# A change to a kernel

A Trainium2 kernel in raw Bass. Each change is traced through the code before it is run; then its result is given, and at the end why.

## The inputs

From the reference program:

~~~python
D_MODEL = 1024
BATCH = 1
SEQ = 128
DEPTH = 1
DEC_BATCH = 1
DEC_SEQ = 128
PAST_LEN = 128
GRID_W = 64
D_S5 = 768
S5_H = 16
N_S5_GROUPS = D_S5 // S5_H
S5_STATE = 64
D_FNET = D_MODEL - D_S5
N_FNET_GROUPS = 4
FNET_GW = D_FNET // N_FNET_GROUPS
N_EXPERTS = 32
TOP_K = 4
D_FF = D_MODEL
SWIGLU_LIMIT = 7.0
SWIGLU_ALPHA = 1.702
RMS_EPS = 1e-6
DT_MIN = 1e-3
DT_MAX = 1e-1
POS_TEMP = 10000.0
kernel_name = 'hymba_s5_fnet_moe_diffusion_step'
_drawn_inputs = setup_inputs
def setup_inputs(seed: int = 0) -> dict:
    key = jax.random.key(seed)
    ks = jax.random.split(key, 32)
    f32 = jnp.float32
    def nrm(k, shape, scale):
        return scale * jax.random.normal(k, shape, f32)
    G, P, H, E, D = N_S5_GROUPS, S5_STATE, S5_H, N_EXPERTS, D_MODEL
    lam_im = jnp.broadcast_to(jnp.pi * jnp.arange(P, dtype=f32), (DEPTH, 2, G, P)) + nrm(ks[7], (DEPTH, 2, G, P), 0.01)
    return {
        'x_prompt': nrm(ks[0], (BATCH, SEQ, D), 1.0),
        'x_sample': nrm(ks[1], (DEC_BATCH, DEC_SEQ, D), 1.0),
        'c': nrm(ks[2], (DEC_BATCH, D), 1.0),
        'state_s5_re': nrm(ks[3], (DEC_BATCH, DEPTH, 2, G, P), 0.3),
        'state_s5_im': nrm(ks[4], (DEC_BATCH, DEPTH, 2, G, P), 0.3),
        'c_ctx': nrm(ks[5], (D,), 1.0),
        'w_ada': nrm(ks[6], (DEPTH, D, 6 * D), D ** -0.5),
        'b_ada': nrm(ks[8], (DEPTH, 6 * D), 0.01),
        'norm1_g': 1.0 + nrm(ks[9], (DEPTH, D), 0.02),
        'w_in': nrm(ks[10], (DEPTH, D, D), D ** -0.5),
        's5_lam_re': -0.5 + nrm(ks[11], (DEPTH, 2, G, P), 0.01),
        's5_lam_im': lam_im,
        's5_log_dt': jax.random.uniform(ks[12], (DEPTH, 2, G), f32, math.log(DT_MIN), math.log(DT_MAX)),
        's5_b_re': nrm(ks[13], (DEPTH, 2, G, P, H), (2 * H) ** -0.5),
        's5_b_im': nrm(ks[14], (DEPTH, 2, G, P, H), (2 * H) ** -0.5),
        's5_c_re': nrm(ks[15], (DEPTH, 2, G, H, P), (2 * P) ** -0.5),
        's5_c_im': nrm(ks[16], (DEPTH, 2, G, H, P), (2 * P) ** -0.5),
        's5_d': nrm(ks[17], (DEPTH, D_S5), 1.0),
        's5_w_glu': nrm(ks[18], (DEPTH, D_S5, D_S5), D_S5 ** -0.5),
        'w_fnet': nrm(ks[19], (DEPTH, N_FNET_GROUPS, FNET_GW, FNET_GW), FNET_GW ** -0.5),
        'w_out': nrm(ks[20], (DEPTH, D, D), D ** -0.5),
        'norm2_g': 1.0 + nrm(ks[21], (DEPTH, D), 0.02),
        'w_router': nrm(ks[22], (DEPTH, D, E), D ** -0.5),
        'b_router': nrm(ks[23], (DEPTH, E), 0.01),
        'w_gate': nrm(ks[24], (DEPTH, E, D, D_FF), D ** -0.5),
        'b_gate': nrm(ks[25], (DEPTH, E, D_FF), 0.01),
        'w_up': nrm(ks[26], (DEPTH, E, D, D_FF), D ** -0.5),
        'b_up': nrm(ks[27], (DEPTH, E, D_FF), 0.01),
        'w_down': nrm(ks[28], (DEPTH, E, D_FF, D), D_FF ** -0.5),
        'b_down': nrm(ks[29], (DEPTH, E, D), 0.01),
        'norm_f_g': 1.0 + nrm(ks[30], (D,), 0.02),
    }
def setup_inputs(seed=0):
    import zlib
    import numpy as np
    out = dict(_drawn_inputs(seed))
    spreads = {}
    factors = {'s5_lam_re': 3.835,
     'b_router': 3.139,
     'b_gate': 8.0,
     'b_up': 8.0,
     'b_down': 8.0,
     'norm_f_g': 2.764}
    for name, (base, spread) in spreads.items():
        noise = np.random.default_rng([zlib.crc32(name.encode()), seed]).standard_normal(out[name].shape)
        drawn = base * np.exp(spread * noise) if base else spread * noise
        out[name] = __import__('jax').numpy.asarray(drawn.astype(out[name].dtype))
    for name, factor in factors.items():
        out[name] = (out[name] * factor).astype(out[name].dtype)
    return out
~~~

## The kernel

This version passes the check below. Parts that the changes do not touch are left out, as marked.

~~~python
import math
from contextlib import ExitStack
import numpy as np
import concourse.bass as bass
from concourse import mybir
F32 = mybir.dt.float32
BF16 = mybir.dt.bfloat16
I32 = mybir.dt.int32
ALU = mybir.AluOpType
ACT = mybir.ActivationFunctionType
AX = mybir.AxisListType
P = 128
D = 1024
L = 128
KD = D // P
CH = 4
NC = L // CH
G = 48
# ... lines 19 to 27 left out
NRT = NR + 1
HALF = 512
QU = D // 4
MODW = 256
# ... lines 32 to 60 left out
    tt = CH * (r % NC) + r // NC
# ... lines 62 to 76 left out
def position_table():
    t = np.arange(L)
    q = D // 4
# ... lines 80 to 84 left out
    return token_rows(np.zeros((L, D), np.float32), lat)
def token_rows(ctx, lat):
    a = np.stack([ctx, lat]).reshape(2, NC, 2, 2, D)
    return a.transpose(3, 0, 1, 2, 4).reshape(P, 2 * D)
# ... lines 89 to 92 left out
def laid_out(x):
# ... lines 94 to 102 left out
    rows = np.concatenate([x['b_ada'][0].reshape(6, 4, MODW), x['norm1_g'][0].reshape(1, 4, MODW),
# ... lines 104 to 107 left out
    w_ada = x['w_ada'][0].reshape(2, 4, P, 6, D).transpose(3, 0, 2, 1, 4).reshape(6, 2, P, 4 * D)
# ... lines 109 to 111 left out
    down = x['w_down'].reshape(1, NE, 4, P, 2, D).transpose(0, 1, 3, 2, 4, 5).reshape(1, NE, D, D)
    return [("constants", constant_tile(x['w_fnet'])), ("positions", position_table()),
            ("tokens", token_rows(x['x_prompt'][0], x['x_sample'][0])), ("params", params), ("b", bt), ("c", ct),
            ("rows", rows), ("skip", skip.reshape(2, HS, NP * HS)), ("w_ada", w_ada), ("w_in5", by_partition(x['w_in'][0][:, :DS5], KD)),
# ... lines 116 to 120 left out
def build(nc, cst_d, pos_d, x_d, params_d, b_d, c_d, rows_d, skip_d, w_ada, w_in5, w_inf, w_glu, w_out, biases, w_router,
          b_router, w_gate, w_up, w_down, norm_f_g, y_rows, new_re, new_im):
    ctx = ExitStack()
    with ctx:
        BASE = 128 + SCRATCH
        SLOT = 4 * D * 4
        RING = BASE
        A_OFF = RING + 3 * SLOT
# ... lines 129 to 133 left out
        X_OFF = RING + 11 * SLOT
        HT_OFF = X_OFF + 8192
        F_OFF = RING + NSLOT * SLOT
        def at(name, off, shape, dt=F32):
            n = int(np.prod(shape[1:])) * (2 if dt == BF16 else 4)
            assert off + n <= 229344, name
            return nc.alloc_sbuf_tensor_at(name, shape, dt, offset=off)
        ring = [at(f"ring{i}", RING + i * SLOT, [P, 4, D]) for i in range(NSLOT)]
        HOME = (((9, 10), (5, 6), (3, 4)), ((7, 8), (1, 2), (11, 0)))
        pairs = {a: at(f"pair{a}", RING + a * SLOT, [P, KD, D]) for a in (1, 3, 5, 7, 9)}
        spare = at("spare", D_OFF, [P, 4, D])
        spare_c = at("spare_c", C_OFF, [P, 4, D])
# ... lines 146 to 148 left out
        pos = at("pos", B_OFF + 12288, [P, 2, D])
        h_tok = at("h_tok", B_OFF + 12288, [P, 2, D])
# ... lines 151 to 154 left out
        braw = at("braw", B_OFF, [NE, 3, D])
        bias_mid = (at("bias_mid0", B_OFF + 19968, [NE, 2, D], BF16), at("bias_mid1", D_OFF, [NE, 1, D], BF16))
# ... lines 157 to 161 left out
        w5 = at("w5", RING, [P, KD, DS5])
        wfn = at("wfn", RING + KD * DS5 * 4, [P, KD, D - DS5])
        rb = at("rb", RING, [P, 3, D])
        h_mid = at("h_mid", RING + 12288, [P, D])
# ... lines 166 to 168 left out
        wout = at("wout", RING + SLOT, [P, NCT, D])
        wout_f = (at("wout_f0", F_OFF + 8192, [P, D]), at("wout_f1", HT_OFF, [P, D]))
        U = at("U", U_OFF, [P, NP, TC])
        scan_p = at("scan_p", U_OFF + 6144, [P, 2, 2 * G])
        x_tok = at("x_tok", X_OFF, [P, 2, D])
# ... lines 174 to 186 left out
        h2 = at("h2", F_OFF, [P, 2, D])
        Bt = at("Bt", F_OFF + 8192, [P, 2, G, HS])
        bias3 = at("bias3", F_OFF + 8192, [96, 3, D], BF16)
        CO = F_OFF + 8192 + 6144
        cst = at("cst", CO, [P, CW])
        CB = CO + _C["triu"][0] * 4
        otmp = at("otmp", CO + _C["ccbd"][0] * 4, [P, HALF])
        selT = at("selT", CB, [P, 2 * P])
        Xs = at("Xs", CB + 1024, [P, QU])
# ... lines 196 to 199 left out
        MD = CO + CW * 4
        mod = at("mod", MD, [P, 6 * MODW])
        gcl = at("gcl", MD, [P, QU])
        acts = at("acts", MD, [P, QU])
        sgm = at("sgm", MD + 1024, [P, QU])
        upc = at("upc", MD + 2048, [P, QU])
        actT = at("actT", MD + 3072, [P, 2, P])
        ys = at("ys", MD + 4096, [P, QU])
# ... lines 208 to 212 left out
        GA = MD + 6 * MODW * 4
# ... lines 214 to 224 left out
        cnt = at("cnt", GA + 1888, [NE, 8])
        cmp = at("cmp", GA + 1920, [NE, 68])
        tbl = at("tbl", GA + 2208, [1, 168], I32)
        brt_f = at("brt_f", GA + 3008, [1, 68])
        full_rounds = at("full_rounds", GA + 3296, [NE, 8])
        rsm = at("rsm", GA + 3328, [P, 2, 2])
        cs = at("cs", GA + 3584, [P, 46])
        ss = at("ss", GA + 3584 + 192, [P, 8])
        wrt = at("wrt", GA + 3584 + 224, [P, KD, NE])
        gate2 = (at("gate2_ctx", MD + 5 * 1024, [P, QU]), at("gate2_lat", GA + 3584 + 224, [P, QU]))
        g2x = at("g2x", GA, [P, QU])
        slot_w = at("slot_w", GA + 1024, [P, 2])
# ... lines 237 to 243 stand in the diff
        ps = ctx.enter_context(nc.psum_tensor("ps", [P, 8, HALF], F32))
        S = {}
        def sem(name):
            if name not in S:
                S[name] = ctx.enter_context(nc.semaphore(name))
            return S[name]
        N_T = 10
        NB = 5
        STAGES = (("hT", (1, 2)), ("m1T", (7,)), ("hTb", (3, 4)), ("gt0a", (2, 3)), ("m1Tb", (7,)), ("gt0b", (4, 6)), ("su", (5,)),
                  ("gt0c", (2, 3)), ("u0", (0, 1)), ("u1a", (4,)), ("gt1", (2, 3, 6, 2, 3, 6)), ("u1b", (5,)),
                  ("U", (0, 1, 2)), ("loc", (3, 4, 0, 1, 2, 3, 4, 0, 1, 2, 3, 4)), ("m12", (0,)), ("uf", (1,)), ("Z", (2, 3)), ("K", (4, 0, 1, 2)), ("yf", (3,)), ("rb0", (2, 3, 4, 6)), ("rb1", (2, 3, 4, 6)), ("y", (4, 6, 7)),
                  ("zT", (4, 6, 7)), ("glu", (4, 6, 7)), ("fin", (5,)), ("g2", (4,)), ("o", (0, 1, 2)), ("xT0", (5, 6)), ("lg0", (4,)), ("xT1", (5,)),
                  ("o3", (3,)), ("xT2", (6, 4)), ("lg1", (7,)), ("rk", (5,)), ("cu", (7,)), ("tb", (7,)))
        first, bank_of, turn_of, uses = {}, [], [], [0] * 8
        for n_, k_ in STAGES:
            first[n_] = len(bank_of)
            for i_ in range(k_ if isinstance(k_, int) else len(k_)):
                b_ = len(bank_of) % NB if isinstance(k_, int) else k_[i_]
                bank_of.append(b_)
                turn_of.append(uses[b_])
                uses[b_] += 1
        bank_full = sem("bank_full")
        bank_drained = [sem(f"bank_drained{b}") for b in range(8)]
        def bank(stage, i=0):
            return ps[:, bank_of[first[stage] + i], :]
        def claim(pe, stage, i=0):
            n = first[stage] + i
            if turn_of[n]:
                pe.wait_ge(bank_drained[bank_of[n]], turn_of[n])
            return bank(stage, i)
        def filled(eng, stage, i=0):
            eng.wait_ge(bank_full, first[stage] + i + 1)
            return bank(stage, i)
        def drained(ins, stage, i=0):
            ins.then_inc(bank_drained[bank_of[first[stage] + i]], 1)
# ... lines 279 to 287 stand in the diff
        EARLY = (((1, 0), 2), ((1, 1), SPARE), ((0, 0), SPARE_C), ((0, 1), 2), ((2, 0), 2), ((2, 1), 0), ((3, 0), 2), ((3, 1), 0),
                 ((4, 0), 2), ((4, 1), 1), ((5, 0), 0), ((5, 1), 2))
        early_home, early_turn, seen = {}, {}, [0] * 5
        for u_, h_ in EARLY:
            early_home[u_], early_turn[u_] = h_, seen[h_]
            seen[h_] += 1
        early_in = [sem(f"early_in{i}") for i in range(5)]
        early_used = [sem(f"early_used{i}") for i in range(5)]
        def early_tile(unit):
            h = early_home[unit]
            return spare if h == SPARE else spare_c if h == SPARE_C else ring[h]
        def early_wait(eng, unit):
            eng.wait_ge(early_in[early_home[unit]], 16 * (early_turn[unit] + 1))
            return early_tile(unit)
        def mod_bank(j):
            b, col = ((5, 0), (7, 0), (6, 0), (6, 1), (7, 0), (5, 0))[j]
            return ps[:, b, col * MODW:(col + 1) * MODW]
        block = ctx.enter_context(nc.Block())
        def store_tokens(eng, tau):
            eng.dma_start(y_rows[tau], yo[:, tau, :]).then_inc(sem("y_out"), 16)
# ... lines 308 to 330 left out
        def _(sp):
# ... lines 332 to 341 left out
            load(x_tok[:, :, :].rearrange("p t d -> p (t d)"), x_d, "x_in")
# ... lines 343 to 369 left out
            for k in range(2):
                load(wout_f[k][:, :], w_out[:, (NCT + k) * D:(NCT + k + 1) * D], "wout_f_in")
# ... lines 372 to 388 left out
            load(wout[:, :, :].rearrange("p k c -> p (k c)"), w_out[:, 0:NCT * D], "wout_in")
# ... lines 390 to 409 left out
            sp.wait_ge(sem("x2_seeded"), 4)
# ... lines 411 to 437 left out
            sp.wait_ge(unit_used[3], done)
            load_matrix(w_down[0, NE - 2], 0, 2)
            done = rounds_before(NE - 2)
            for m in range(2):
                sp.wait_ge(unit_used[m], done)
                load_matrix(W3[m][0, NE - 1], 1, m)
            sp.wait_ge(unit_used[2], done)
            load_half(w_down[0, NE - 1], 1, 0)
            sp.wait_ge(unit_used[0], rounds_before(NE - 1))
            load(gfs[:, :], norm_f_g, "gainf_in")
            sp.wait_ge(unit_used[3], done)
            for k in range(4):
# ... lines 450 to 456 stand in the diff
            kb, r, g2 = i // 4, i // 2 % 2, i % 2
            at0, rows = g2 * G + 16 * kb, slice(64 * d, 64 * d + 64)
            chunks = b[rows].rearrange("p (c x) -> p c x", x=16)
            return copy(SL[rows, 1:NC + 1, r, at0:at0 + 16], chunks[:, ::-1, :] if d else chunks)
        def uc_out(copy, b, tau, n, jj):
            return copy(uc[:, 24 * n:24 * n + 24, 2 * tau + jj, :],
                        b[64 * jj:64 * jj + 64, 0:384].rearrange("p (g h) -> p g h", h=HS))
        def zt_out(copy, b, kb):
            return copy(zT[:, 2 * kb:2 * kb + 2, :].rearrange("p g (j x) -> p j g x", j=CH),
                        b.rearrange("p (j g x) -> p j g x", j=CH, g=2))
        def one_stream(a, s):
            return a.rearrange("p (a s c) -> p a s c", s=2, c=NC)[:, :, s, :]
        def state_rows(copy, t, d):
            rows = slice(64 * d, 64 * d + 64)
            chunks = slice(NC - 1 - t, NC - 5 - t if t < NC - 4 else None, -1) if d else slice(t, t + 4)
            return copy(SC[rows, :, :, :, :].rearrange("p r g k (s c) -> p (r g k s) c", c=NC)[:, :, chunks],
                        SL[rows, t:t + 4, :, :].rearrange("p t r x -> p (r x) t"))
# ... lines 474 to 478 left out
        def _(pool):
# ... lines 480 to 486 left out
            for g2 in range(2):
                r0 = 64 * g2 + 32
                pool.tensor_tensor(KK[r0:r0 + 16, 0, :, :], KK[r0:r0 + 16, 0, :, :], skip[r0:r0 + 16, :, :], ALU.add)\
# ... lines 490 to 504 left out
            for tau in range(2):
                if tau:
                    pool.wait_ge(sem("h2_ready"), 2)
                    for b_ in range(2):
                        h = slice(b_ * HALF, (b_ + 1) * HALF)
                        pool.wait_ge(sem("x2_ready"), 3 + 2 * b_)
                        pool.tensor_tensor(h_mid[:, h], x_tok[:, tau, h], rb[:, 2, h], ALU.mult).then_inc(sem("hg_ready"), 1)
                else:
                    pool.wait_ge(sem("x2_ready"), 2)
                    pool.tensor_tensor(h_mid[:, :], x_tok[:, tau, :], rb[:, 2, :], ALU.mult).then_inc(sem("hg_ready"), 1)
                    for b_ in range(2):
                        pool.wait_ge(sem("hr_ready"), 2)
                        h = slice(b_ * HALF, (b_ + 1) * HALF)
                        pool.tensor_tensor(by_k(tau, b_), natural(h_mid[:, h]), natural(rb[:, 1, h]), ALU.add)\
                            .then_inc(sem("h2_ready"), 1)
            pool.memset(ys[:, :], 0.0).then_inc(sem("ys_ready"), 1)
            pool.wait_ge(sem("tables"), 1)
            pool.memset(selT[:, :], 0.0).then_inc(sem("selT_ready"), 2)
        @block.tensor
        def _(pe):
# ... lines 525 to 530 left out
            def mod_half(j, b_, ks=range(4)):
                out = mod_bank(j)
                w = early_wait(pe, (j, b_))
                for k in ks:
                    kk = 4 * b_ + k
                    for q in range(4):
                        ins = pe.matmul(out[32 * q:32 * q + 32, :], cs[:, 2 * kk:2 * kk + 32],
                                        w[:, k, q * MODW:(q + 1) * MODW], start=(kk == 0), stop=(kk == 7 and j == 1),
                                        skip_group_check=True)
# ... lines 540 to 548 left out
                for q in range(4):
                    ins = pe.matmul(out[32 * q:32 * q + 32, :], ident[:, 32 * q:32 * q + 32], mod[:, j * MODW:(j + 1) * MODW],
                                    start=False, stop=True, skip_group_check=True)
# ... lines 552 to 582 left out
            def project(n, tau, b, ready):
                for k in range(KD):
# ... lines 585 to 588 left out
                    ins = pe.matmul(b[:, 0:384], hT[:, k, tau * P:(tau + 1) * P], w5[:, k, n * 384:(n + 1) * 384],
                                    start=(k == 0), stop=(n == 1 and k == KD - 1), skip_group_check=True)
# ... lines 591 to 606 left out
            for kk in range(2):
                for q in range(4):
                    k = 2 * q + kk
                    ins = pe.matmul(b[32 * q:32 * q + 32, 0:384], shift_cols[:, 2 * k:2 * k + 32], w5[:, k, 0:384],
                                    start=(kk == 0), stop=(kk == 1), skip_group_check=True)
# ... lines 612 to 616 left out
            for tau in range(2):
                full(pe.matmul(u0[tau][:, 0:384], C("ssel"), shift_u[:, :], start=False, stop=True, skip_group_check=True))
# ... lines 619 to 636 left out
            for kb in range(3):
                for r in range(2):
                    banks = [claim(pe, "loc", 4 * kb + 2 * r + g2) for g2 in range(2)]
                    for n in range(8):
                        k = 8 * kb + n
                        for g2 in range(2):
                            rows = slice(64 * g2, 64 * g2 + 64)
                            o = banks[g2].rearrange("p (c n s) -> p n s c", n=8, s=2)
                            ins = pe.matmul(o[:, n], GT[rows, r, k, :], U[rows, k, :].rearrange("p (s c) -> p s c", c=NC),
# ... lines 646 to 693 left out
            def spread_row(j, stage, col):
                for q in range(4):
                    rows = slice(32 * q, 32 * q + 32)
                    ins = pe.matmul(bank(stage, q)[:, col:col + MODW], C("ssel", rows), mod[rows, j * MODW:(j + 1) * MODW],
                                    start=True, stop=True, skip_group_check=True)
# ... lines 699 to 706 left out
            def project_out(b, tau, dh, ks, last_k):
                for k in ks:
                    w = wout_f[k - NCT] if k >= NCT else wout[:, k, :]
                    ins = pe.matmul(b, ycT[:, k, tau * P:(tau + 1) * P], w[:, dh * HALF:(dh + 1) * HALF],
                                    start=(k == NCT), stop=(k == last_k), skip_group_check=True)
# ... lines 712 to 722 left out
            turn_rows(ps[:, 7, 0:256], 3)
            turn_rows(ps[:, 7, 256:512], 4).then_inc(sem("mT_full"), 1)
# ... lines 725 to 732 left out
            for k in range(KD):
                pe.matmul(ps[0:2, 5, 0:NE], modT2[:, 0, k, :], wrt[:, k, :], start=(k == 0), stop=False, skip_group_check=True)
            pe.matmul(ps[0:2, 5, 0:NE], C("ones", slice(0, 1))[:, 0:2], brt[:, :], start=False, stop=True,
                      skip_group_check=True).then_inc(sem("lgr_full"), 1)
# ... lines 737 to 739 left out
            for kb in range(3):
                b = claim(pe, "y", kb)
                for kk in range(8):
                    k = 8 * kb + kk
                    for g2 in range(2):
                        rows = slice(64 * g2, 64 * g2 + 64)
                        ins = pe.matmul(b[rows, kk * 64:(kk + 1) * 64], U[rows, k, :], T[rows, :, k, :],
                                        start=(kk == 0), stop=False, skip_group_check=True)
            pe.wait_ge(sem("lgr_ready"), 2)
            pe.matmul(ps[:, 5, 256:256 + NE + 2], C("ssel", slice(0, 2)), lgr[:, :], start=True, stop=True)\
                .then_inc(sem("lgc_full"), 1)
            pe.wait_ge(sem("states_laid"), NC // 2)
            for kb in range(3):
                b = bank("y", kb)
                for kk in range(8):
                    k = 8 * kb + kk
                    for r in range(2):
                        for g2 in range(2):
                            g = 2 * k + g2
                            ins = pe.matmul(b[64 * g2:64 * g2 + 64, kk * 64:(kk + 1) * 64],
                                            SC[:, r, g2, k, :], ca[:, r, 1:5, g, :],
                                            start=False, stop=(r == 1), skip_group_check=True)
# ... lines 762 to 786 left out
            for st in range(2):
                for q in range(4):
                    one_row = ident[:, 32 * q + st:32 * q + st + 1].broadcast_to([P, 32])
                    ins = pe.matmul(b[32 * q:32 * q + 32, st * QU:(st + 1) * QU], one_row, mod[:, 5 * MODW:6 * MODW],
                                    start=True, stop=True, skip_group_check=True)
            full(ins)
            pe.wait_ge(sem("wout_in"), 16)
            def turn_x2(b, tau, i):
                for n in range(4):
                    kt = 4 * i + n
                    ins = tr(b[:, n * P:(n + 1) * P], x_tok[:, tau, kt * P:(kt + 1) * P])
# ... lines 798 to 824 left out
            pe.matmul(rk[:, 0:NE], C("triu"), gt[:, 0, :], start=True, stop=True, skip_group_check=True)
            pe.matmul(rk[:, NE:2 * NE], C("ones"), gt[:, 0, :], start=False, stop=False, skip_group_check=True)
            pe.matmul(rk[0:NE, 64:65], gt[:, 0, :], C("ones")[:, 0:1], start=False, stop=False, skip_group_check=True)
            x2 = [claim(pe, "xT2", i) for i in range(2)]
            for i in range(2):
                pe.wait_ge(sem("x2_ready"), 4 + i)
                for n in range(2):
                    ins = tr(x2[i][:, n * P:(n + 1) * P], x_tok[:, 1, (4 + 2 * i + n) * P:(5 + 2 * i + n) * P])
# ... lines 833 to 837 left out
            def gather(r):
                pe.wait_ge(sem("sel_ready"), r + 1)
                for tau in range(2):
                    for dq in range(4):
                        ins = pe.matmul(pX[32 * dq:32 * dq + 32, :], sel[:, tau, :],
                                        h2[:, tau, dq * QU:(dq + 1) * QU], start=(tau == 0), stop=(tau == 1),
                                        skip_group_check=True)
# ... lines 845 to 851 left out
            pe.matmul(rk[0:NE, 64:65], gt[:, 1, :], C("ones")[:, 0:1], start=False, stop=True, skip_group_check=True)
            full(pe.matmul(rk[:, NE:2 * NE], C("triu"), gt[:, 1, :], start=False, stop=True, skip_group_check=True))
            pe.wait_ge(sem("h2_ready"), 4)
            gather(0)
            pe.wait_ge(sem("rounds_ready"), 1)
            b = claim(pe, "cu")
            full(pe.matmul(b[0:NE, 0:1], C("triu", slice(0, NE))[:, 0:NE], cnt[:, 1:2], start=True, stop=True))
            turn_x(0)
            pe.wait_ge(sem("cmp_ready"), 1)
            b = claim(pe, "tb")
            pe.matmul(b[0:1, 0:NRT], C("ones", slice(0, NE))[:, 0:1], cmp[:, 0:NRT], start=True, stop=True)
            pe.matmul(b[0:1, NRT:2 * NRT], cnt[:, 1:2], cmp[:, 0:NRT], start=True, stop=True)
            pe.matmul(b[0:1, 2 * NRT + NE:2 * NRT + NE + 1], cnt[:, 1:2], C("ones", slice(0, NE))[:, 0:1], start=True, stop=True)
            full(pe.matmul(b[0:1, 2 * NRT:2 * NRT + NE], cnt[:, 1:2], C("triu", slice(0, NE))[:, 0:NE],
                           start=True, stop=True))
# ... lines 867 to 877 stand in the diff
                pe.wait_ge(sem("selb_ready"), R + 1)
                for m, out in ((0, pG), (1, pU)):
                    if m == 1:
                        pe.wait_ge(sem("selT_ready"), 2 * R + 2)
                    for fq in range(4):
                        pe.matmul(out[32 * fq:32 * fq + 32, :], selb[:, :], bias3[:, m, fq * QU:(fq + 1) * QU],
                                  start=True, stop=False, skip_group_check=True)
                    for k in range(KD):
                        if k == 0:
                            pe.wait_ge(unit_in[turn][m], 16 * pair + 16)
                        for fq in range(4):
                            ins = pe.matmul(out[32 * fq:32 * fq + 32, :], XT[:, k % 2, (k // 2) * 32:(k // 2) * 32 + 32],
                                            tile_of(turn, m, k)[:, fq * QU:(fq + 1) * QU], start=False,
                                            stop=(k == KD - 1), skip_group_check=True)
# ... lines 892 to 898 left out
                for dq in range(4):
                    ins = pe.matmul(pY[32 * dq:32 * dq + 32, :], selb[:, :], bias3[:, 2, dq * QU:(dq + 1) * QU],
                                    start=True, stop=False, skip_group_check=True)
# ... lines 902 to 912 left out
                for k in range(KD):
# ... lines 914 to 917 left out
                    for dq in range(4):
                        ins = pe.matmul(pY[32 * dq:32 * dq + 32, :], actT[:, k % 2, (k // 2) * 32:(k // 2) * 32 + 32],
                                        tile_of(turn, 2, k)[:, dq * QU:(dq + 1) * QU], start=False, stop=(k == KD - 1),
                                        skip_group_check=True)
                    if k % 4 == 3:
                        ins.then_inc(unit_used[2 + k // 4], 1)
            for bb_ in range(8):
                pe.wait_ge(bank_drained[bb_], uses[bb_] - (bb_ == bank_of[first["tb"]]))
            def round_start(e):
                return pe.value_load(tbl[0:1, bass.ds(e + 2 * NRT, 1)], min_val=0, max_val=NR)
            pe.wait_ge(sem("x2_seeded"), 4)
# ... lines 929 to 944 left out
        def _(act):
            def copy_signal(dst, src, stage, i, s):
                drained(act.copy(dst, src), stage, i)
# ... lines 948 to 956 left out
            for tau in range(2):
                act.wait_ge(sem("pos_added"), tau + 1)
                act.activation(h_tok[:, tau, :], x_tok[:, tau, :], ACT.Square, scale=D ** -0.5, accum_out=ss[:, tau:tau + 1])\
                    .then_inc(sem("ss_ready"), 1)
            act.wait_ge(sem("ss_ready"), 2)
            act.activation(ss[:, 4:6], ss[:, 0:2], ACT.Sqrt, bias=EPS).then_inc(sem("rms_ready"), 1)
            act.wait_ge(sem("rs_ready"), 1)
            for tau in range(2):
                act.mul(h_tok[:, tau, :], x_tok[:, tau, :], ss[:, 6 + tau:7 + tau]).then_inc(sem("h_ready"), 1)
            act.wait_ge(sem("powers"), 1)
            act.copy(P4[0:64, :, :, :], Ap[0:64, :, 3::-1, :]).then_inc(sem("P4_ready"), 1)
            act.copy(P4[64:128, :, :, :], Ap[64:128, :, 0:4, :]).then_inc(sem("P4_ready"), 1)
            def turned(stage, cols):
                b = filled(act, stage)[:, 0:256].rearrange("p (k q r) -> p k q r", k=2, q=4)
                drained(act.copy(cols.rearrange("p (q k s) -> p k q s", k=2, s=2), b[:, :, :, 0:2]), stage)
                emptied(act, stage)
            turned("m1T", scale_cols[:, :])
            for k in range(KD):
                b = filled(act, "hT" if k < 4 else "hTb", k // 2 % 2)[:, (k % 2) * 256:(k % 2 + 1) * 256]
                for s in range(2):
                    act.mul(one_stream(hT[:, k, :], s), one_stream(b, s), scale_cols[:, 2 * k + s:2 * k + s + 1]).then_inc(sem("hT_scaled"), 1)
                if k % 2 == 1:
                    act.wait_ge(sem("hT_scaled"), 2 * k + 2)
                    act.sem_inc(bank_drained[bank_of[first["hT" if k < 4 else "hTb"] + k // 2 % 2]], 1)
            act.copy(Aj[0:64, :, :, :], Ap[0:64, :, 1:5, :]).then_inc(sem("tables_laid"), 1)
            act.copy(Aj[64:128, :, :, :], Ap[64:128, :, 4:0:-1, :]).then_inc(sem("tables_laid"), 1)
# ... lines 983 to 986 left out
            act.copy(a4(0, 0), per_stream(Ap[:, 0, 4, :])).then_inc(sem("tables_laid"), 1)
            act.copy(a4(0, 1), per_stream(Ap[:, 0, 4, :])).then_inc(sem("tables_laid"), 1)
            act.copy(a4(1, 0), per_stream(Ap[:, 1, 4, :])).then_inc(sem("tables_laid"), 1)
            act.mul(a4(1, 1), per_stream(Ap[:, 1, 4, :]), -1.0).then_inc(sem("tables_laid"), 1)
            def gt_out(r, stage, i, at):
                b = filled(act, stage, i)
                drained(act.copy(GT[:, r, 4 * at:4 * at + 4, :], b.rearrange("p (k x) -> p k x", x=P)), stage, i)
# ... lines 994 to 998 left out
            fwd, bwd = slice(0, 64), slice(64, 128)
            for x in (0, 2):
                act.copy(bb[fwd, 0, :, x, :], gm[fwd, 0, :, 3, :]).then_inc(sem("bb_laid"), 1)
            for x in (1, 2):
                act.copy(bb[bwd, 0, :, x, :], gm[bwd, 0, :, 0, :]).then_inc(sem("bb_laid"), 1)
# ... lines 1004 to 1008 left out
            act.copy(mod[:, 0:MODW], mod_bank(0)).then_inc(sem("shift_row"), 1)
# ... lines 1010 to 1025 left out
            def uc_halves(n, tau, stage, i):
                b = filled(act, stage, i)
                uc_out(act.copy, b, tau, n, 0).then_inc(sem("uc_ready"), 1)
                drained(uc_out(act.copy, b, tau, n, 1), stage, i)
# ... lines 1030 to 1037 left out
            act.copy(bb[fwd, 1, :, 0, :], gm[fwd, 1, :, 3, :]).then_inc(sem("bb_laid"), 1)
            act.copy(bb[bwd, 1, :, 1, :], gm[bwd, 1, :, 0, :]).then_inc(sem("bb_laid"), 1)
            act.mul(bb[fwd, 1, :, 2, :], gm[fwd, 1, :, 3, :], -1.0).then_inc(sem("bb_laid"), 1)
            act.mul(bb[bwd, 1, :, 2, :], gm[bwd, 1, :, 0, :], -1.0).then_inc(sem("bb_laid"), 1)
# ... lines 1042 to 1047 left out
            for i in range(12):
                loc_out(act.copy, filled(act, "loc", i), i, 0).then_inc(sem("loc_ready_act"), 1)
# ... lines 1050 to 1054 left out
            def lay_states(t, halves=(0, 1)):
                act.wait_ge(sem("state"), t + 3)
                for d in halves:
                    state_rows(act.copy, t, d).then_inc(sem("states_laid"), 1)
# ... lines 1059 to 1061 left out
            for t in range(2):
                ins = act.copy(ufT[:, t, :, :].rearrange("p s (j c) -> p s j c", c=NC),
# ... lines 1064 to 1082 left out
            def spread(stage, j, col):
                src = [filled(act, stage, q) for q in range(4)][3]
                for b0, b1, q in ((2, 4, 0), (4, 5, 2), (6, 7, 3)):
                    act.copy(rb[:, j, q * MODW:(q + b1 - b0) * MODW].rearrange("p (b c) -> p b c", c=MODW),
                             ps[:, b0:b1, col:col + MODW]).then_inc(sem("rb_parts"), 1)
# ... lines 1088 to 1091 left out
            for q in range(4):
                act.sem_inc(bank_drained[bank_of[first["rb0"] + q]], 1)
# ... lines 1094 to 1097 left out
            for q in range(4):
                act.sem_inc(bank_drained[bank_of[first["rb1"] + q]], 1)
            act.sem_inc(sem("rb_ready"), 3)
            act.wait_ge(sem("mT_full"), 1)
            mT = ps[:, 7, :].rearrange("p (j k q r) -> p j k q r", j=2, k=2, q=4)
            for j in range(2):
                act.copy(modT2[:, j, :, :].rearrange("p (q k) s -> p k q s", k=2), mT[:, j, :, :, 0:2])\
# ... lines 1105 to 1109 left out
            act.copy(lgr[:, NE:NE + 2], C("eye", slice(0, 2))[:, 0:2]).then_inc(sem("lgr_ready"), 1)
            act.wait_ge(sem("lgr_full"), 1)
            act.copy(lgr[:, 0:NE], ps[0:2, 5, 0:NE]).then_inc(sem("lgr_ready"), 1)
            lay_states(24)
            act.wait_ge(sem("lgc_full"), 1)
            act.copy(lgc[:, :], ps[:, 5, 256:256 + NE + 2]).then_inc(sem("lgc_ready"), 1)
# ... lines 1116 to 1122 left out
            for kb in range(3):
                b = filled(act, "zT", kb)
                drained(zt_out(act.copy, b, kb), "zT", kb)
# ... lines 1126 to 1135 left out
            act.copy(gate2[0][:, :], b[:, 0:QU]).then_inc(sem("gate2_ready"), 1)
            drained(act.copy(gate2[1][:, :], b[:, QU:2 * QU]), "g2")
# ... lines 1138 to 1140 left out
            act.activation(ss[:, 2:3], ss[:, 4:5], ACT.Sqrt)
# ... lines 1142 to 1148 left out
            act.activation(h2[:, 0, :], x_tok[:, 0, :], ACT.Square, scale=D ** -0.5, accum_out=ss[:, 0:1]).then_inc(sem("ss_ready"), 1)
            act.wait_ge(sem("ss_ready"), 3)
            act.activation(ss[:, 4:5], ss[:, 0:1], ACT.Sqrt, bias=EPS).then_inc(sem("rms_ready"), 1)
            act.wait_ge(sem("rs_ready"), 2)
            act.wait_ge(sem("hg_ready"), 1)
            for b_ in range(2):
                h = slice(b_ * HALF, (b_ + 1) * HALF)
                act.mul(h_mid[:, h], h_mid[:, h], ss[:, 6:7]).then_inc(sem("hr_ready"), 1)
# ... lines 1157 to 1161 left out
            act.activation(h2[:, 1, 0:HALF], x_tok[:, 1, 0:HALF], ACT.Square, scale=D ** -0.5, accum_out=ss[:, 3:4])\
                .then_inc(sem("half_squared"), 1)
            act.wait_ge(sem("half_squared"), 1)
            act.activation(ss[:, 3:4], ss[:, 3:4], ACT.Identity, bias=EPS).then_inc(sem("half_squared"), 1)
            act.wait_ge(sem("x2_ready"), 5)
            act.activation(h2[:, 1, HALF:D], x_tok[:, 1, HALF:D], ACT.Square, scale=D ** -0.5, accum_out=ss[:, 1:2])\
                .then_inc(sem("ss_ready"), 1)
            act.wait_ge(sem("half_squared"), 2)
            act.wait_ge(sem("ss_ready"), 4)
            act.activation(ss[:, 5:6], ss[:, 1:2], ACT.Sqrt, bias=ss[:, 3:4]).then_inc(sem("rms_ready"), 1)
            act.wait_ge(sem("rs_ready"), 3)
            for b_ in range(2):
# ... lines 1174 to 1183 stand in the diff
                act.wait_ge(sem("gathered"), r + 1)
                act.copy(Xs[:, :], pX).then_inc(sem("Xs_ready"), 1)
            empty_x(0)
            act.wait_ge(sem("X_turned"), 1)
            act.copy(XT[:, :, :], pT.rearrange("p (n x) -> p n x", x=P)).then_inc(sem("XT_ready"), 1)
            act.wait_ge(sem("tables"), 1)
            total = act.value_load(tbl[0:1, 2 * NRT + NE:2 * NRT + NE + 1], min_val=NE, max_val=NR)
            with act.Fori(0, total) as R:
                act.wait_ge(sem("gcl_ready"), R + 1)
                act.activation(sgm[:, :], gcl[:, :], ACT.Sigmoid, scale=1.702).then_inc(sem("sgm_ready"), 1)
                empty_x(R + 1)
                act.wait_ge(sem("sel_turned"), R + 1)
                for st in range(2):
                    act.activation(one_stream(selT[:, :], st), one_stream(pS, st), ACT.Identity,
                                   accum_out=slot_w[:, st:st + 1]).then_inc(sem("selT_ready"), 1)
# ... lines 1199 to 1212 stand in the diff
        @block.vector
        def _(dve):
            n_ = [0]
            def link(ins):
                n_[0] += 1
                ins.then_inc(sem("dve_chain"), 1)
                dve.wait_ge(sem("dve_chain"), n_[0])
            def tt(o, a, b_, op):
                link(dve.tensor_tensor(o, a, b_, op))
            v = lambda i: sc[:, i, :]
            dve.wait_ge(sem("params_in"), 16)
            lr, li = PT[:, 0:48], PT[:, 48:96]
# ... lines 1225 to 1229 left out
            link(dve.tensor_scalar(v(5), v(2), 1.0 / TWO_PI, ROUND_MAGIC, ALU.mult, ALU.add))
            link(dve.tensor_scalar(v(5), v(5), -ROUND_MAGIC, None, ALU.add))
            link(dve.scalar_tensor_tensor(out=v(6), in0=v(5), scalar=-C1, in1=v(2), op0=ALU.mult, op1=ALU.add))
            link(dve.scalar_tensor_tensor(out=v(6), in0=v(5), scalar=-C2, in1=v(6), op0=ALU.mult, op1=ALU.add))
            link(dve.scalar_tensor_tensor(out=v(6), in0=v(5), scalar=-C3, in1=v(6), op0=ALU.mult, op1=ALU.add))
# ... lines 1235 to 1237 left out
            link(dve.tensor_scalar(v(7), v(7), -1.0, math.pi / 2, ALU.mult, ALU.add))
# ... lines 1239 to 1246 left out
            tt(v(10), v(10), v(11), ALU.add)
# ... lines 1248 to 1255 left out
            def cmul(ore, oim, ar, ai, br, bi, t):
# ... lines 1257 to 1261 left out
                tt(oim, oim, t, ALU.add)
            dve.wait_ge(sem("x_in"), 16)
            dve.wait_ge(sem("pos_in"), 16)
            for tau in range(2):
                tt(x_tok[:, tau, :], x_tok[:, tau, :], pos[:, tau, :], ALU.add)
# ... lines 1267 to 1270 left out
            link(dve.reciprocal(ss[:, 6:8], ss[:, 4:6]))
            dve.sem_inc(sem("rs_ready"), 1)
            cmul(A(0, 4), A(1, 4), A(0, 2), A(1, 2), A(0, 2), A(1, 2), v(5))
            dve.sem_inc(sem("powers"), 1)
            link(dve.tensor_scalar(v(12), A(0, 1), -1.0, None, ALU.add))
            tt(v(13), v(12), v(0), ALU.mult)
            tt(v(5), A(1, 1), li, ALU.mult)
            tt(v(13), v(13), v(5), ALU.add)
# ... lines 1279 to 1286 left out
            tt(scale_row, mod_bank(1), scale_row, ALU.add)
            link(dve.scalar_tensor_tensor(out=scale_row, in0=scale_row, scalar=1.0, in1=gains[:, 0, :], op0=ALU.add, op1=ALU.mult))
# ... lines 1289 to 1301 left out
            tt(gm[:, 1], gm[:, 1], prod[:, :, :, :], ALU.add)
# ... lines 1303 to 1324 left out
            for i in range(12):
                link(loc_out(dve.tensor_copy, filled(dve, "loc", i), i, 1))
                dve.wait_ge(sem("loc_ready_act"), i + 1)
                dve.sem_inc(bank_drained[bank_of[first["loc"] + i]], 1)
            def both(step):
                return SL[:, step, :, :]
            for step in range(NC):
                link(dve.tensor_tensor(scan_w[:, :, :, :], a4c[:, :, :, :],
                                       both(step).unsqueeze(1).broadcast_to([P, 2, 2, 2 * G]), ALU.mult))
                link(dve.tensor_tensor(scan_p[:, :, :], scan_w[:, 0, :, :], scan_w[:, 1, ::-1, :], ALU.add))
                dve.tensor_tensor(both(step + 1), both(step + 1), scan_p[:, :, :], ALU.add).then_inc(sem("state"), 1)
# ... lines 1336 to 1342 left out
            for n, mid in ((slice(0, 2), bias_mid[0]), (slice(2, 3), bias_mid[1])):
# ... lines 1344 to 1354 left out
            def residual(tau, dh, stage, i=0):
                h = slice(dh * HALF, (dh + 1) * HALF)
                b = filled(dve, stage, i)
                tt(otmp[:, :], b, rb[:, 0, h], ALU.mult)
                dve.sem_inc(bank_drained[bank_of[first[stage] + i]], 1)
                for h in ((h,) if tau == 0 or dh == 0 else (slice(HALF, HALF + 256), slice(HALF + 256, D))):
                    tt(x_tok[:, tau, h], x_tok[:, tau, h], otmp[:, h.start - dh * HALF:h.stop - dh * HALF], ALU.add)
                    dve.sem_inc(sem("x2_ready"), 1)
            def scales(tau):
                dve.wait_ge(sem("rms_ready"), 2 + tau)
                link(dve.reciprocal(ss[:, 6 + tau:7 + tau], ss[:, 4 + tau:5 + tau]))
                dve.sem_inc(sem("rs_ready"), 1)
                tt(rsm[:, tau, :], lgc[:, NE:NE + 2], ss[:, 6 + tau:7 + tau].broadcast_to([P, 2]), ALU.mult)
            def logits(tau):
                b = filled(dve, f"lg{tau}")
                link(dve.scalar_tensor_tensor(out=lg[:, tau, :], in0=b[:, 0:NE], scalar=rsm[:, tau, 0:1], in1=lgc[:, 0:NE],
                                              op0=ALU.mult, op1=ALU.add))
                link(dve.scalar_tensor_tensor(out=lg[:, tau, :], in0=b[:, NE:2 * NE], scalar=rsm[:, tau, 1:2],
                                              in1=lg[:, tau, :], op0=ALU.mult, op1=ALU.add))
                dve.sem_inc(bank_drained[bank_of[first[f"lg{tau}"]]], 1)
# ... lines 1375 to 1390 left out
            for i in range(2):
                b = filled(dve, "xT2", i)
                link(dve.tensor_copy(hT[:, 4 + 2 * i:6 + 2 * i, P:2 * P], b[:, 0:2 * P].rearrange("p (k x) -> p k x", x=P)))
                dve.sem_inc(bank_drained[bank_of[first["xT2"] + i]], 1)
# ... lines 1395 to 1399 left out
            for b_ in range(2):
                h = slice(b_ * HALF, (b_ + 1) * HALF)
                dve.wait_ge(sem("hr_ready"), 3 + b_)
                tt(by_k(1, b_), natural(h_mid[:, h]), natural(rb[:, 1, h]), ALU.add)
# ... lines 1404 to 1410 left out
            link(dve.scalar_tensor_tensor(out=r1c[:, 0:2], in0=b[:, 0:2 * NE:NE], scalar=1.0, in1=gt[:, :, 0],
                                          op0=ALU.add, op1=ALU.mult))
# ... lines 1413 to 1416 left out
            link(dve.tensor_scalar(full_rounds[:, :], C("iota", slice(0, NE))[:, 0:8], float(SL_), cnt[:, 0:1],
                                   ALU.mult, ALU.is_lt))
            link(dve.tensor_reduce(cnt[:, 1:2], full_rounds[:, :], AX.X, ALU.add))
            dve.sem_inc(sem("rounds_ready"), 1)
            link(dve.scalar_tensor_tensor(out=rank[:, :, :], in0=b[:, 0:2 * NE].rearrange("p (t e) -> p t e", e=NE),
                                          scalar=1.0, in1=gt[:, :, :], op0=ALU.add, op1=ALU.mult))
            dve.sem_inc(bank_drained[bank_of[first["rk"]]], 1)
            link(dve.tensor_scalar(rank[:, :, :], rank[:, :, :], -1.0, None, ALU.add))
            b = filled(dve, "cu")
            tt(cnt[:, 4:5], b[0:NE, 0:1], cnt[:, 1:2], ALU.add)
            dve.sem_inc(bank_drained[bank_of[first["cu"]]], 1)
            link(dve.tensor_scalar(cmp[:, 0:NRT], C("iota", slice(0, NE))[:, 0:NRT], cnt[:, 4:5], None, ALU.is_ge))
# ... lines 1429 to 1431 left out
            link(dve.tensor_reduce(r1c[:, 4:6], ex[:, :, :], AX.X, ALU.add))
# ... lines 1433 to 1437 left out
            tt(brt_f[:, 0:NRT], C("iota", slice(0, 1))[:, 0:NRT], b[0:1, NRT:2 * NRT], ALU.subtract)
            link(dve.tensor_scalar(tbl[:, NRT:2 * NRT], brt_f[:, 0:NRT], float(SL_), None, ALU.mult))
            dve.sem_inc(bank_drained[bank_of[first["tb"]]], 1)
# ... lines 1441 to 1462 left out
            with dve.Fori(0, total) as R:
# ... lines 1464 to 1472 left out
                dve.scalar_tensor_tensor(out=upc[:, :], in0=upc[:, :], scalar=1.0, in1=gcl[:, :], op0=ALU.add,
# ... lines 1474 to 1480 left out
                dve.tensor_copy(actT[:, :, :], pA.rearrange("p (n x) -> p n x", x=P)).then_inc(sem("actT_ready"), 1)
                dve.wait_ge(sem("X_turned"), R + 2)
                dve.tensor_copy(XT[:, :, :], pT.rearrange("p (n x) -> p n x", x=P)).then_inc(sem("XT_ready"), 1)
                dve.wait_ge(sem("selT_ready"), 2 * R + 4)
                dve.tensor_scalar(slot_s[:, :], slot_w[:, :], 0.0, None, ALU.is_gt).then_inc(sem("slot_s_ready"), 1)
                dve.wait_ge(sem("slot_s_ready"), R + 1)
                dve.tensor_scalar(g2x[:, :], gate2[0][:, :], slot_s[:, 0:1], None, ALU.mult).then_inc(sem("g2x_ready"), 1)
                dve.wait_ge(sem("g2x_ready"), 2 * R + 1)
                dve.scalar_tensor_tensor(out=g2x[:, :], in0=gate2[1][:, :], scalar=slot_s[:, 1:2], in1=g2x[:, :],
                                         op0=ALU.mult, op1=ALU.add).then_inc(sem("g2x_ready"), 1)
                dve.wait_ge(sem("g2x_ready"), 2 * R + 2)
                dve.wait_ge(unit_used[3], R + 1)
# ... lines 1493 to 1521 stand in the diff
    from concourse.bass_utils import run_bass_kernel_spmd
    nc = bacc.Bacc("TRN2", target_bir_lowering=False, num_devices=1, dynamic_dma_scratch_size=SCRATCH)
    arrays, args = {}, []
    for name, a in laid_out({k: np.asarray(v) for k, v in inputs.items()}):
        a = np.ascontiguousarray(a)
        arrays[f"in_{name}"] = a
        args.append(nc.dram_tensor(f"in_{name}", a.shape, mybir.dt.from_np(a.dtype), kind="ExternalInput").ap())
    for i, shape in enumerate(_OUTS):
        args.append(nc.dram_tensor(f"out_{i}", shape, F32, kind="ExternalOutput").ap())
    build(nc, *args)
    r = run_bass_kernel_spmd(nc, [arrays], core_ids=[0])
    out = [r.results[0][f"out_{i}"] for i in range(len(_OUTS))]
    tokens = np.asarray(out[0]).reshape(2, 2, 2, NC, D).transpose(2, 3, 0, 1, 4).reshape(2, 1, L, D)
    return tokens[0], tokens[1], out[1], out[2]
~~~

## The check

Each version is built for the chip and then run in the instruction-level simulator with its race detector on. The run must end, and the outputs must be finite and agree with the reference within bounds. A version can fail by a data race, a semaphore race, a deadlock, NaN or inf, wrong values, a read of memory that it has not written, or a refusal by the build. The simulator fills memory that was never written with NaN and refuses most reads of bytes that still belong to an earlier tile.

## Change 1, to the kernel above

~~~diff
--- before.py
+++ after.py
@@ -237,7 +237,7 @@
         slot_s = at("slot_s", GA + 1056, [P, 2])
         gfs = at("gfs", RING + HOME[0][0][0] * SLOT, [P, D])
         yo = at("yo", RING + SLOT, [P, 2, D])
-        sq_end = at("sq_end", RING + SLOT + 8192, [P, 4, HALF])
+        sq_end = at("sq_end", RING + SLOT + 8192, [P, 2, D])
         def C(name, rows=slice(None)):
             a, b = _C[name]
             return cst[rows, a:b]
@@ -279,9 +279,9 @@
         def emptied(eng, stage, i=0):
             n = first[stage] + i
             eng.wait_ge(bank_drained[bank_of[n]], turn_of[n] + 1)
-        OUT = [[ps[:, dq, tau * QU:(tau + 1) * QU] for dq in range(4)] for tau in range(2)]
-        def out_half(h):
-            return ps[:, 2 * h:2 * h + 2, :].rearrange("p q (t c) -> p q t c", t=2)
+        OUT = [[ps[:, 2 * tau + dq // 2, dq % 2 * QU:(dq % 2 + 1) * QU] for dq in range(4)] for tau in range(2)]
+        def out_tile(tau):
+            return ps[:, 2 * tau:2 * tau + 2, :].rearrange("p b c -> p (b c)")
         pG, pU, pX, pY = (ps[:, b, 0:QU] for b in (4, 5, 6, 7))
         pA, pS, pT = (ps[:, b, QU:2 * QU] for b in (4, 5, 6))
         SPARE, SPARE_C = 3, 4
@@ -450,7 +450,7 @@
                 sp.dma_start(ring[HOME[1][2][1]][:, k, :],
                              w_down[0, NE - 1].rearrange("(p b k) c -> b p k c", p=P, b=2)[1][:, k, :])\
                     .then_inc(last_in[k], 16)
-            sp.wait_ge(sem("y_ready"), 1)
+            sp.wait_ge(sem("y_first"), 1)
             store_tokens(sp, 0)
             sp.wait_ge(sem("y_out"), 16 * 2)
         def loc_out(copy, b, i, d):
@@ -867,11 +867,10 @@
             def scatter(r):
                 pe.wait_ge(sem("ys_ready"), r + 2)
                 pe.wait_ge(sem("selT_ready"), 2 * r + 4)
-                for tau in range(2):
-                    for dq in range(4):
-                        rows = slice(32 * dq, 32 * dq + 32)
-                        ins = pe.matmul(OUT[tau][dq], selT[rows, tau * P:(tau + 1) * P], ys[rows, :],
-                                        start=False, stop=False, skip_group_check=True)
+                for tau, dq in ((0, 0), (0, 2), (1, 1), (1, 3), (0, 1), (0, 3), (1, 0), (1, 2)):
+                    rows = slice(32 * dq, 32 * dq + 32)
+                    ins = pe.matmul(OUT[tau][dq], selT[rows, tau * P:(tau + 1) * P], ys[rows, :],
+                                    start=False, stop=False, skip_group_check=True)
                 ins.then_inc(sem("scattered"), 1)
             def expert_round(R, pair, turn, last=False, bound=None):
                 pe.wait_ge(sem("XT_ready"), R + 1)
@@ -1174,10 +1173,9 @@
                 h = slice(b_ * HALF, (b_ + 1) * HALF)
                 act.wait_ge(sem("hg_ready"), 2 + b_)
                 act.mul(h_mid[:, h], h_mid[:, h], ss[:, 7:8]).then_inc(sem("hr_ready"), 1)
-            for dq in range(4):
-                act.wait_ge(bank_drained[dq], uses[dq])
-                act.copy(ps[:, dq, :].rearrange("p (t c) -> p t c", t=2), x_tok[:, :, dq * QU:(dq + 1) * QU])\
-                    .then_inc(sem("x2_seeded"), 1)
+            for n in range(4):
+                act.wait_ge(bank_drained[n], uses[n])
+                act.copy(ps[:, n, :], x_tok[:, n // 2, n % 2 * HALF:(n % 2 + 1) * HALF]).then_inc(sem("x2_seeded"), 1)
             act.wait_ge(sem("lmax_ready"), 1)
             act.activation(ex[:, :, :], eq[0][:, :, :], ACT.Exp).then_inc(sem("ex_ready"), 1)
             def empty_x(r):
@@ -1199,14 +1197,16 @@
             act.activation(ss[:, 2:3], ss[:, 6:7], ACT.Sqrt)
             act.wait_ge(sem("scattered"), total + 1)
             for tau in range(2):
-                for h in range(2):
-                    if h or tau:
-                        act.wait_ge(sem("xg_ready"), 2 * tau + h)
-                    act.activation(sq_end[:, 2 * tau + h, :].rearrange("p (q c) -> p q c", q=2), out_half(h)[:, :, tau, :], ACT.Square,
-                                   scale=D ** -0.5, accum_out=rsm[:, tau, h:h + 1]).then_inc(sem("ss_ready"), 1)
-                act.wait_ge(sem("ms_ready"), tau + 1)
+                if tau == 1:
+                    act.wait_ge(sem("xg_ready"), 1)
+                act.activation(sq_end[:, tau, :], out_tile(tau), ACT.Square, scale=D ** -0.5, accum_out=ss[:, tau:tau + 1])\
+                    .then_inc(sem("ss_ready"), 1)
+                act.wait_ge(sem("ss_ready"), 5 + tau)
                 act.activation(ss[:, 4 + tau:5 + tau], ss[:, tau:tau + 1], ACT.Sqrt, bias=EPS).then_inc(sem("rms_ready"), 1)
-            act.wait_ge(sem("y_ready"), 2)
+            act.wait_ge(sem("rs_ready"), 5)
+            act.wait_ge(sem("xg_ready"), 1)
+            act.mul(yo[:, 1, HALF:D], yo[:, 1, HALF:D], ss[:, 7:8]).then_inc(sem("y_ready"), 1)
+            act.wait_ge(sem("y_ready"), 3)
             store_tokens(act, 1)
             act.wait_ge(sem("y_out"), 16 * 2)
             act.wait_ge(sem("state_out"), 64)
@@ -1493,29 +1493,20 @@
                 dve.tensor_tensor(ys[:, :], pY, g2x[:, :], ALU.mult).then_inc(sem("ys_ready"), 1)
             dve.wait_ge(sem("scattered"), total + 1)
             dve.wait_ge(sem("gainf_in"), 16)
-            def with_gain(tau, h):
-                cols = slice(h * HALF, (h + 1) * HALF)
-                dve.tensor_tensor(yo[:, tau, cols].rearrange("p (q c) -> p q c", q=2), out_half(h)[:, :, tau, :],
-                                  gfs[:, cols].rearrange("p (q c) -> p q c", q=2), ALU.mult).then_inc(sem("xg_ready"), 1)
-            def mean_square(tau):
-                dve.wait_ge(sem("ss_ready"), 6 + 2 * tau)
-                tt(ss[:, tau:tau + 1], rsm[:, tau, 0:1], rsm[:, tau, 1:2], ALU.add)
-                dve.sem_inc(sem("ms_ready"), 1)
-            def finish(tau):
+            def with_gain(tau):
+                dve.tensor_tensor(yo[:, tau, :], out_tile(tau), gfs[:, :], ALU.mult).then_inc(sem("xg_ready"), 1)
+            def root(tau):
                 dve.wait_ge(sem("rms_ready"), 4 + tau)
                 link(dve.reciprocal(ss[:, 6 + tau:7 + tau], ss[:, 4 + tau:5 + tau]))
-                dve.wait_ge(sem("xg_ready"), 2 * tau + 2)
-                link(dve.tensor_scalar(yo[:, tau, :], yo[:, tau, :], ss[:, 6 + tau:7 + tau], None, ALU.mult))
-                dve.sem_inc(sem("y_ready"), 1)
-            with_gain(0, 1)
+                dve.sem_inc(sem("rs_ready"), 1)
+            with_gain(1)
             dve.wait_ge(sem("ss_ready"), 5)
-            with_gain(0, 0)
-            mean_square(0)
-            with_gain(1, 1)
-            finish(0)
-            mean_square(1)
-            with_gain(1, 0)
-            finish(1)
+            with_gain(0)
+            root(0)
+            dve.wait_ge(sem("xg_ready"), 2)
+            dve.tensor_scalar(yo[:, 0, :], yo[:, 0, :], ss[:, 6:7], None, ALU.mult).then_inc(sem("y_first"), 1)
+            root(1)
+            dve.tensor_scalar(yo[:, 1, 0:HALF], yo[:, 1, 0:HALF], ss[:, 7:8], None, ALU.mult).then_inc(sem("y_ready"), 2)
 _OUTS = [(2, P, D), (1, 1, 2, G, ST), (1, 1, 2, G, ST)]
 def kernel(**inputs):
     import concourse.bacc as bacc
~~~

### Trace

1. Inventory of the diff.
   - `sq_end` changes shape from [P,4,512] to [P,2,1024] at the same offset.
   - `OUT[tau][dq]` moves from bank dq, half tau, to bank 2·tau+dq//2, half dq%2. `out_half` becomes `out_tile`.
   - SP waits on `y_first` instead of `y_ready`.
   - `scatter` uses a new order of the eight (tau, dq) pairs.
   - The ACT seeding of banks 0-3 goes bank by bank.
   - The ACT tail does one Square per tau, with new counts on `ss_ready`, `xg_ready`, `rs_ready` and `y_ready`, plus a new `act.mul` on half of yo.
   - The DVE tail has `with_gain(tau)` and `root(tau)`, and splits the last scaling with ACT. `ms_ready` and the end use of `rsm` go away.

2. `sq_end` bytes: 2·1024·4 = 8192, and before 4·512·4 = 8192. `yo` fills RING+SLOT up to +8192, and SLOT is 16384, so both lie in slot 1 exactly as before. That slot is `HOME[1][1][0]`, a weight home read by PE. The first writers of yo and `sq_end` both follow `wait_ge(sem("scattered"), total + 1)`, the PE's last scatter, so the weight reads are over.

3. Seed against layout. ACT writes `ps[:, n, :]` from `x_tok[:, n // 2, n % 2 * HALF:...]`.
   - n=0: tau 0, columns 0-511. n=1: tau 0, 512-1023. n=2: tau 1, 0-511. n=3: tau 1, 512-1023.
   - `OUT[0][1]` is bank 0, columns 256-511, which is token column 256. `OUT[1][2]` is bank 3, columns 0-255, which is tau 1 column 512.
   - `ys[rows 32dq]` holds column group dq. All eight agree, and `out_tile(tau)` flattens banks 2tau and 2tau+1 into columns 0-1023 in order.

4. Does a seed read an unfinished x_tok? `residual` raises `x2_ready` to 1 and 2 for tau 0, then 3, 4 and 5 for tau 1. ACT has already waited for 5 before its second Square of tau 1. The bank waits `bank_drained[n] >= uses[n]` stay for n = 0..3. `x2_seeded` still reaches 4 and the printed waits ask for 4.

5. Do the `has_written` bits still let `start=False` add onto an ACT seed? By the Trainium skill's PSUM page, ACT writes leave the bits alone, and a matmul without `first_mm` adds only where the bit is set. The last stages in banks 0,1,2 are "o" and in bank 3 "o3". `project_out` uses `rhs` of HALF columns and M=128, so all 512 columns of all four quadrants are set. The new layout uses the same four whole banks, so each scatter adds onto the seed.

6. Scatter. Row tile = dq, bank = 2tau+dq//2:
   - order (0,0): bank 0 row 0; (0,2): bank 1 row 2; (1,1): bank 2 row 1; (1,3): bank 3 row 3;
   - then (0,1): bank 0 row 1; (0,3): bank 1 row 3; (1,0): bank 2 row 0; (1,2): bank 3 row 2.

   All eight pairs occur once. Before, each bank had one row tile; now it has two. The PSUM page warns that two TensorE writes from different row tiles into one bank may collide if they overlap. Can (0,0) and (0,1) overlap? (0,1) needs row group 1, in which (1,1) is still streaming, and (1,1) started after (0,0); the tensor page says matmuls start and end in program order. So (0,1) streams after (1,1) has streamed, hence after (0,0) of the same length.
   - Bank 1: (0,3) follows (1,3) in row 3, which started after (0,2).
   - Bank 2: (1,0) starts no earlier than (0,1), which follows (1,1).
   - Bank 3: (1,2) starts no earlier than (0,3), which follows (1,3).

   The margin is a few ns by that model, and the skill gives no explicit guarantee for it. In program terms all are writes of one in-order engine to disjoint columns. Across rounds, `ys_ready >= r + 2` puts a DVE result between two scatters.

7. `scattered` increments once, on `ins` of (1,2), the last issued. Matmuls complete in order, so it covers all eight.

8. `ss_ready` count. The first block gives 2, then tau 0 gives 3 and tau 1 gives 4. At the end the Square of tau 0 makes 5 and that of tau 1 makes 6. ACT waits 5+tau before each Sqrt, which covers its own accumulator output. DVE waits 5 before `with_gain(0)`.

9. Bank sharing in the tail.
   - ACT Square(0) reads banks 0,1 while DVE `with_gain(1)` reads banks 2,3: no common bank.
   - ACT Square(1) reads 2,3 after `xg_ready >= 1`. Only `with_gain(1)` can make it 1 first, being earlier on the FIFO DVE.
   - DVE `with_gain(0)` reads 0,1 after `ss_ready >= 5`, when Square(0) is done.

   Each has one PSUM input and SBUF output, with matching [P,1024] shapes. PE is finished by the `scattered` wait.

10. Deadlock check. `with_gain(1)` needs only `scattered` and `gainf_in`; Square(0) needs only `scattered`. Square(1) needs xg 1, and `with_gain(0)` needs ss 5. Neither circles back.
   - `rms_ready`: 1, then 2 and 3, and the final Sqrts make 4 and 5. `root(0)` waits 4 and `root(1)` waits 5.
   - `rs_ready`: 1, then `scales` gives 2 and 3, and the roots 4 and 5. ACT's wait for 5 means `root(1)` is complete, since `link` waits for the reciprocal before `sem_inc`.

   The chain ends.

11. Small columns of ss. The warm-up `ACT.Sqrt` reads `ss[:, 6:7]`, and `root(0)` rewrites it. That is ordered by rms 4, raised by a later instruction on the FIFO ACT queue. ACT writing `ss[:, 1:2]` and `ss[:, 5:6]` beside DVE work on columns 4 and 6 shares no element. Removed `mean_square` carried the wait `ss_ready >= 6 + 2*tau`; its reader of partial sums is gone as well.

12. Final scaling. DVE waits xg 2 before scaling `yo[:, 0, :]`, so both gain products have landed. That in-place op raises `y_first`, and SP stores tau 0 after it. DVE then scales `yo[:, 1, 0:HALF]` and adds 2 to `y_ready`; ACT scales `yo[:, 1, HALF:D]` and adds 1. The halves are disjoint. Is wait 3 reachable by one of them? The amounts are 2 and 1, so 3 needs both in either order. ACT's operand is ready through `rs_ready >= 5` and `xg_ready >= 1`.

13. Stores. Both raise `y_out` by 16 and both engines wait for 32, the full total, so a partial count cannot satisfy it. yo is not rewritten after.

14. Values. One accumulator over 1024 columns at scale D^-0.5 gives the mean square, replacing a sum of two halves. EPS enters in the Sqrt bias as before. x·g·(1/rms) is unchanged.

15. Weighing. No printed wait is left short, and the layout matches at seed, scatter and readout. The riskiest new access is the pair of row tiles per bank in `scatter`, spaced by the order `(0, 0), (0, 2), (1, 1), (1, 3), (0, 1), ...`. For the cross-engine reads, `act.wait_ge(sem("xg_ready"), 1)` and `dve.wait_ge(sem("ss_ready"), 5)` close them. A pass is expected.

Verdict before the run: it passes the check (chance of passing: 88 in 100).

### Result

The version failed with a data race.

~~~text
PsumBankConflict: PSUM bank conflict (core 0): PE WRITE(ps) and the earlier PE WRITE(ps) both use PSUM bank 0, partitions 0-31, and nothing orders them: the earlier instruction is PE instruction #963 and engine PE is only synchronized with PE instructions through #882. PSUM collision: two Tensor Engine matmuls from different row tiles (stationary operands at SBUF partitions 0 and 32, tiling mode 32x128) write the same PSUM bank quadrant (partitions 0-127 and 0-127) without ordering. The PE array runs different row tiles of one tiling mode concurrently; on trn2 this is NRT error 1004 (PSUM_COLLISION) at 4 or more fp32 columns per matmul and silently wrong sums at 1-2 columns.
Prior Instruction I-1572 :  PE Matmult wait:S[selT_ready]>=R[PE_tmp_1569] out=[dt.float32@ps_set:[[4096, 128], [1, 256]]] in=[dt.float32@ys_128_set:[[256, 32], [1, 256]], dt.float32@selT_116_set:[[256, 32], [1, 128]]] start_tensor_calc=False stop_tensor_calc=False tile_size=(32, 128) tile_position=(0, 0) 
Current Instruction I-1576 :  PE Matmult out=[dt.float32@ps_set+256:[[4096, 128], [1, 256]]] in=[dt.float32@ys_128_set+8192:[[256, 32], [1, 256]], dt.float32@selT_116_set+8192:[[256, 32], [1, 128]]] start_tensor_calc=False stop_tensor_calc=False tile_size=(32, 128) tile_position=(32, 0) 
~~~

## Trying a fix

The message names two PE matmuls into bank 0: I-1572 reads `ys` at partition 0 and writes columns 0-255, and I-1576 reads at partition 32 and writes columns 256-511. These are pairs (0, 0) and (0, 1) of `scatter`. The changed line `OUT = ...` puts dq 0 and 1 of a tau into one bank, where each bank formerly had one row tile. Three matmuls stand between them, but no wait: PE is synchronized only through #882, and the earlier write is #963. Step 6 relied on stream timing instead. Banks 1, 2 and 3 have the same slip. A repair must order the first four writes before the last four; one completion wait there cures all banks and keeps the layout the tail needs.

~~~diff
--- before.py
+++ after.py
@@ -868,5 +868,8 @@
                 pe.wait_ge(sem("ys_ready"), r + 2)
                 pe.wait_ge(sem("selT_ready"), 2 * r + 4)
-                for tau, dq in ((0, 0), (0, 2), (1, 1), (1, 3), (0, 1), (0, 3), (1, 0), (1, 2)):
+                for n, (tau, dq) in enumerate(((0, 0), (0, 2), (1, 1), (1, 3), (0, 1), (0, 3), (1, 0), (1, 2))):
+                    if n == 4:
+                        ins.then_inc(sem("half_scattered"), 1)
+                        pe.wait_ge(sem("half_scattered"), r + 2)
                     rows = slice(32 * dq, 32 * dq + 32)
                     ins = pe.matmul(OUT[tau][dq], selT[rows, tau * P:(tau + 1) * P], ys[rows, :],
~~~

The increment sits on (1, 3), the fourth matmul, and matmuls complete in order, so the wait puts all four first writes before the second four. The count r + 2 assumes a first call with r = -1, which the seeds of `ys_ready` and `selT_ready` and the final `total + 1` support. Across rounds, `unit_used[3]`, the DVE write of `ys` and `ys_ready` likely order the reuse. The left-out call sites and one more semaphore are the remaining risk. Chance of passing: 88 in 100.

The patched version passed the check.

The run confirms that one completion wait between the fourth and fifth matmul of `scatter` cures the fault; the patched version was not run on a chip. The bank layout and the tail stay. The try's "must" is stronger than the rule: only the two writes of each bank need an order, and one wait between the halves is a simple way to give all four banks theirs. The first call with r = -1 and the order across rounds rest on left-out lines, as the forecast says. The pass fits both, without testing either alone.

## Why change 1 failed

The Trainium skill's PSUM page gives the rule: different row tiles may not access one bank at the same time, and software must synchronise them. Disjoint columns are no exception. Before the change `OUT` used bank `dq`, so each bank met one row tile in the scatters.

On a chip, overlap would mean error 1004 at 256 columns. Whether the row-group spacing prevents it is not run, and the pages leave it unclear.

The trace in hindsight. Step 6 found the exact pair and then closed it wrongly. It argued that (0,1) "streams after (1,1) has streamed, hence after (0,0)", admitted that the skill gives "no explicit guarantee for it", and still passed it. Start and finish order of matmuls was taken as a substitute for the synchronisation that the PSUM page demands of software.

Its phrase "one in-order engine to disjoint columns" is no defence, because the collision goes by bank and quadrant. The diff shows eight matmuls with no increment until after the last and no wait between them, which settles the case.

The sentence on rounds is incomplete. `ys_ready` alone does not show that the earlier scatter has finished. The rewrite of `ys` follows `dve.wait_ge(unit_used[3], R + 1)`, which covers that scatter if PE issues it before the last down matmul of round R; the lines that call `scatter` are left out. The patched version adds no wait of its own between rounds, and it passed.

To carry over. When a PSUM layout change makes matmuls of one tiling mode whose stationary operands start at different 32-partition groups share a bank and quadrant, look for a completion wait or an explicit drain between them. List order, intervening matmuls and disjoint columns do not replace it.
